# Opening of the first layer's mixer: tensor-engine warm-up, first value slab in plain fp32, reordered split products

A Trainium2 kernel in Tile, reviewed for correctness before it was run.

## The reference

~~~python
import math
import jax, jax.numpy as jnp
from jax import lax
import numpy as np
D_MODEL = 1024
BATCH = 1
SEQ = 256
DEPTH = 2
MLA_HEADS = 4
MLA_NOPE = 128
MLA_ROPE = 64
MLA_V = 128
MLA_Q_RANK = 384
MLA_KV_RANK = 256
ROPE_THETA = 10000.0
DIFF_HEADS = 4
DIFF_QK = 64
DIFF_V = 2 * DIFF_QK
MIX_WIDTH = MLA_HEADS * MLA_V + DIFF_HEADS * DIFF_V
IN_SIZES = (MLA_Q_RANK, MLA_KV_RANK, MLA_ROPE,
            DIFF_HEADS * 2 * DIFF_QK, DIFF_HEADS * 2 * DIFF_QK, DIFF_HEADS * DIFF_V)
IN_COLS = MLA_Q_RANK + MLA_KV_RANK + MLA_ROPE + 3 * DIFF_HEADS * 2 * DIFF_QK
NUM_BUCKETS = 32
MAX_DISTANCE = 128
D_FF_DENSE = 2816
N_EXPERTS = 8
TOP_K = 2
D_FF_EXPERT = 3584
N_DENSE = (DEPTH + 1) // 2
N_MOE = DEPTH // 2
DN_ALPHA = (2 * DEPTH) ** 0.25
DN_BETA = (8 * DEPTH) ** -0.25
BLOCK_Q = 128
kernel_name = "hybrid_mla_diffattn_deepnorm_moe"
def layer_norm(x, g, b, eps=1e-5):
    xf = x.astype(jnp.float32)
    mu = jnp.mean(xf, -1, keepdims=True)
    var = jnp.mean(jnp.square(xf - mu), -1, keepdims=True)
    return ((xf - mu) * lax.rsqrt(var + eps) * g.astype(jnp.float32) + b.astype(jnp.float32)).astype(x.dtype)
def rms_norm(x, g, eps):
    xf = x.astype(jnp.float32)
    return (xf * lax.rsqrt(jnp.mean(jnp.square(xf), -1, keepdims=True) + eps) * g.astype(jnp.float32)).astype(x.dtype)
def rope_tables(seq):
    pos = jnp.arange(seq, dtype=jnp.float32)
    inv = 1.0 / (ROPE_THETA ** (jnp.arange(0, MLA_ROPE, 2, dtype=jnp.float32) / MLA_ROPE))
    ang = pos[:, None] * inv[None, :]
    return jnp.cos(ang), jnp.sin(ang)
def apply_rope(x, cos, sin):
    xf = x.astype(jnp.float32)
    x1, x2 = jnp.split(xf, 2, axis=-1)
    return jnp.concatenate([x1 * cos - x2 * sin, x2 * cos + x1 * sin], -1).astype(x.dtype)
def t5_causal_bucket(n):
    max_exact = NUM_BUCKETS // 2
    nf = jnp.maximum(n, 1).astype(jnp.float32)
    large = max_exact + (jnp.log(nf / max_exact) / math.log(MAX_DISTANCE / max_exact)
                         * (NUM_BUCKETS - max_exact)).astype(jnp.int32)
    large = jnp.minimum(large, NUM_BUCKETS - 1)
    return jnp.where(n < max_exact, n, large)
def _block_positions(q0, seq):
    qpos = q0 + jnp.arange(BLOCK_Q)
    kpos = jnp.arange(seq)
    return qpos, kpos, kpos[None, :] <= qpos[:, None]
def mla_attention(q_nope, q_rope, k_nope, k_rope, v):
    b, s, h, dv = v.shape
    scale = (MLA_NOPE + MLA_ROPE) ** -0.5
    def block(q0):
        qn = lax.dynamic_slice_in_dim(q_nope, q0, BLOCK_Q, 1)
        qr = lax.dynamic_slice_in_dim(q_rope, q0, BLOCK_Q, 1)
        logits = (jnp.einsum('bqhd,bkhd->bhqk', qn, k_nope).astype(jnp.float32)
                  + jnp.einsum('bqhd,bkd->bhqk', qr, k_rope).astype(jnp.float32)) * scale
        _, _, mask = _block_positions(q0, s)
        p = jax.nn.softmax(jnp.where(mask, logits, -jnp.inf), axis=-1).astype(v.dtype)
        return jnp.einsum('bhqk,bkhd->bqhd', p, v)
    out = lax.map(block, jnp.arange(s // BLOCK_Q) * BLOCK_Q)
    return jnp.moveaxis(out, 0, 1).reshape(b, s, h, dv)
def diff_attention(q, k, v, bias_dist, lam):
    b, s, h, dv = v.shape
    scale = DIFF_QK ** -0.5
    def block(q0):
        qb = lax.dynamic_slice_in_dim(q, q0, BLOCK_Q, 1)
        logits = jnp.einsum('bqhcd,bkhcd->bhcqk', qb, k).astype(jnp.float32) * scale
        qpos, kpos, mask = _block_positions(q0, s)
        rel = jnp.maximum(qpos[:, None] - kpos[None, :], 0)
        bias = jnp.transpose(bias_dist[rel], (2, 0, 1))
        logits = jnp.where(mask, logits + bias[None, :, None], -jnp.inf)
        p = jax.nn.softmax(logits, axis=-1)
        a = (p[:, :, 0] - lam * p[:, :, 1]).astype(v.dtype)
        return jnp.einsum('bhqk,bkhd->bqhd', a, v)
    out = lax.map(block, jnp.arange(s // BLOCK_Q) * BLOCK_Q)
    return jnp.moveaxis(out, 0, 1).reshape(b, s, h, dv)
def hybrid_mixer(x, w_in, q_norm, kv_norm, w_uq, w_uk, w_uv, lam_params, diff_norm, w_o,
                 cos, sin, bias_dist, lambda_init):
    b, s, _ = x.shape
    h = x @ w_in
    splits, acc = [], 0
    for size in IN_SIZES[:-1]:
        acc += size
        splits.append(acc)
    c_q, c_kv, k_r, dq, dk, dv = jnp.split(h, splits, axis=-1)
    q = (rms_norm(c_q, q_norm, 1e-6) @ w_uq).reshape(b, s, MLA_HEADS, MLA_NOPE + MLA_ROPE)
    q_nope = q[..., :MLA_NOPE]
    q_rope = apply_rope(q[..., MLA_NOPE:], cos[None, :, None], sin[None, :, None])
    c_kv = rms_norm(c_kv, kv_norm, 1e-6)
    k_nope = (c_kv @ w_uk).reshape(b, s, MLA_HEADS, MLA_NOPE)
    v_mla = (c_kv @ w_uv).reshape(b, s, MLA_HEADS, MLA_V)
    k_rope = apply_rope(k_r, cos[None], sin[None])
    mla_out = mla_attention(q_nope, q_rope, k_nope, k_rope, v_mla).reshape(b, s, MLA_HEADS * MLA_V)
    lp = lam_params.astype(jnp.float32)
    lam = jnp.exp(jnp.sum(lp[0] * lp[1])) - jnp.exp(jnp.sum(lp[2] * lp[3])) + lambda_init
    dq = dq.reshape(b, s, DIFF_HEADS, 2, DIFF_QK)
    dk = dk.reshape(b, s, DIFF_HEADS, 2, DIFF_QK)
    dv = dv.reshape(b, s, DIFF_HEADS, DIFF_V)
    d_out = diff_attention(dq, dk, dv, bias_dist, lam)
    d_out = rms_norm(d_out, diff_norm, 1e-5) * (1.0 - lambda_init)
    merged = jnp.concatenate([mla_out, d_out.reshape(b, s, DIFF_HEADS * DIFF_V)], axis=-1)
    return merged @ w_o
def swiglu(x, wg, wu, wd):
    return (jax.nn.silu(x @ wg) * (x @ wu)) @ wd
def moe_swiglu(x, router, wg, wu, wd):
    b, s, d = x.shape
    xf = x.reshape(b * s, d)
    logits = (xf @ router).astype(jnp.float32)
    top_v, top_i = lax.top_k(logits, TOP_K)
    gates = jax.nn.softmax(top_v, axis=-1)
    dense_g = jnp.sum(jax.nn.one_hot(top_i, N_EXPERTS, dtype=jnp.float32) * gates[..., None], axis=1).astype(x.dtype)
    y = jnp.zeros_like(xf)
    for e in range(N_EXPERTS):
        y = y + dense_g[:, e:e + 1] * swiglu(xf, wg[e], wu[e], wd[e])
    return y.reshape(b, s, d)
def setup_inputs(seed: int = 0) -> dict:
    key = jax.random.key(seed)
    ks = jax.random.split(key, 24)
    def nrm(k, shape, scale):
        return jax.random.normal(k, shape, jnp.float32) * scale
    col_scale = jnp.concatenate([jnp.ones((IN_COLS - DIFF_HEADS * DIFF_V,), jnp.float32),
                                 jnp.full((DIFF_HEADS * DIFF_V,), DN_BETA, jnp.float32)])
    return {
        "x": nrm(ks[0], (BATCH, SEQ, D_MODEL), 1.0),
        "rel_bias": nrm(ks[1], (NUM_BUCKETS, DIFF_HEADS), 0.5),
        "w_in": nrm(ks[2], (DEPTH, D_MODEL, IN_COLS), D_MODEL ** -0.5) * col_scale,
        "mla_q_norm": 1.0 + nrm(ks[3], (DEPTH, MLA_Q_RANK), 0.02),
        "mla_kv_norm": 1.0 + nrm(ks[4], (DEPTH, MLA_KV_RANK), 0.02),
        "mla_w_uq": nrm(ks[5], (DEPTH, MLA_Q_RANK, MLA_HEADS * (MLA_NOPE + MLA_ROPE)), MLA_Q_RANK ** -0.5),
        "mla_w_uk": nrm(ks[6], (DEPTH, MLA_KV_RANK, MLA_HEADS * MLA_NOPE), MLA_KV_RANK ** -0.5),
        "mla_w_uv": nrm(ks[7], (DEPTH, MLA_KV_RANK, MLA_HEADS * MLA_V), MLA_KV_RANK ** -0.5 * DN_BETA),
        "diff_lambda": nrm(ks[8], (DEPTH, 4, DIFF_QK), 0.1),
        "diff_norm": 1.0 + nrm(ks[9], (DEPTH, DIFF_V), 0.02),
        "w_o": nrm(ks[10], (DEPTH, MIX_WIDTH, D_MODEL), MIX_WIDTH ** -0.5 * DN_BETA),
        "ln1_g": 1.0 + nrm(ks[11], (DEPTH, D_MODEL), 0.02),
        "ln1_b": nrm(ks[12], (DEPTH, D_MODEL), 0.02),
        "ln2_g": 1.0 + nrm(ks[13], (DEPTH, D_MODEL), 0.02),
        "ln2_b": nrm(ks[14], (DEPTH, D_MODEL), 0.02),
        "ffn_w_gate": nrm(ks[15], (N_DENSE, D_MODEL, D_FF_DENSE), D_MODEL ** -0.5 * DN_BETA),
        "ffn_w_up": nrm(ks[16], (N_DENSE, D_MODEL, D_FF_DENSE), D_MODEL ** -0.5 * DN_BETA),
        "ffn_w_down": nrm(ks[17], (N_DENSE, D_FF_DENSE, D_MODEL), D_FF_DENSE ** -0.5 * DN_BETA),
        "moe_router": nrm(ks[18], (N_MOE, D_MODEL, N_EXPERTS), D_MODEL ** -0.5),
        "moe_w_gate": nrm(ks[19], (N_MOE, N_EXPERTS, D_MODEL, D_FF_EXPERT), D_MODEL ** -0.5 * DN_BETA),
        "moe_w_up": nrm(ks[20], (N_MOE, N_EXPERTS, D_MODEL, D_FF_EXPERT), D_MODEL ** -0.5 * DN_BETA),
        "moe_w_down": nrm(ks[21], (N_MOE, N_EXPERTS, D_FF_EXPERT, D_MODEL), D_FF_EXPERT ** -0.5 * DN_BETA),
    }
def reference(x, rel_bias, w_in, mla_q_norm, mla_kv_norm, mla_w_uq, mla_w_uk, mla_w_uv,
              diff_lambda, diff_norm, w_o, ln1_g, ln1_b, ln2_g, ln2_b,
              ffn_w_gate, ffn_w_up, ffn_w_down, moe_router, moe_w_gate, moe_w_up, moe_w_down):
    seq = x.shape[1]
    cos, sin = rope_tables(seq)
    bias_dist = rel_bias.astype(jnp.float32)[t5_causal_bucket(jnp.arange(seq))]
    for l in range(DEPTH):
        lambda_init = 0.8 - 0.6 * math.exp(-0.3 * l)
        mix = hybrid_mixer(x, w_in[l], mla_q_norm[l], mla_kv_norm[l], mla_w_uq[l], mla_w_uk[l],
                           mla_w_uv[l], diff_lambda[l], diff_norm[l], w_o[l],
                           cos, sin, bias_dist, lambda_init)
        x = layer_norm(DN_ALPHA * x + mix, ln1_g[l], ln1_b[l])
        if l % 2 == 0:
            f = swiglu(x, ffn_w_gate[l // 2], ffn_w_up[l // 2], ffn_w_down[l // 2])
        else:
            f = moe_swiglu(x, moe_router[l // 2], moe_w_gate[l // 2], moe_w_up[l // 2], moe_w_down[l // 2])
        x = layer_norm(DN_ALPHA * x + f, ln2_g[l], ln2_b[l])
    return x
_drawn_inputs = setup_inputs
def setup_inputs(seed=0):
    import zlib
    import numpy as np
    out = dict(_drawn_inputs(seed))
    spreads = {}
    factors = {'mla_q_norm': 8.0, 'mla_kv_norm': 8.0, 'diff_lambda': 4.604, 'diff_norm': 8.0}
    for name, (base, spread) in spreads.items():
        noise = np.random.default_rng([zlib.crc32(name.encode()), seed]).standard_normal(out[name].shape)
        drawn = base * np.exp(spread * noise) if base else spread * noise
        out[name] = __import__('jax').numpy.asarray(drawn.astype(out[name].dtype))
    for name, factor in factors.items():
        out[name] = (out[name] * factor).astype(out[name].dtype)
    return out
~~~

## The kernel before

This version passed the check below.

Parts that the change does not touch are left out, as marked.

~~~python
import math
from contextlib import ExitStack, nullcontext
import numpy as np
import concourse.bass as bass
import concourse.bacc as bacc
import concourse.tile as tile
from concourse import mybir
from concourse.bass_utils import run_bass_kernel_spmd
from concourse.masks import make_identity
F32 = mybir.dt.float32
F32R = mybir.dt.float32r
BF16 = mybir.dt.bfloat16
I32 = mybir.dt.int32
AF = mybir.ActivationFunctionType
ALU = mybir.AluOpType
AX = mybir.AxisListType
PSUM = bass.MemoryType.PSUM
DRAM = bass.MemoryType.DRAM
P = 128
S = 256
D = 1024
KD = D // P
DEPTH = 2
HEADS = 4
NOPE, ROPE = 128, 64
QR, KVR = 384, 256
FF = 2816
E = 8
FE = 3584
RAW, RAW2 = 4, 2
ORDER = [3, 0, 1, 4, 5, 6, 7, 2]
BOUNDS = [32, 64, 96, 128, 160]
NBUCKET = 32
MAXDIST = 128
ALPHA = (2 * DEPTH) ** 0.25
NEG = -1.0e30
C_KV, C_KR, C_DQ, C_DK, C_DV = 384, 640, 704, 1216, 1728
_INS = ['x', 'rel_bias', 'w_in', 'mla_q_norm', 'mla_kv_norm', 'mla_w_uq', 'mla_w_uk', 'mla_w_uv',
        'diff_lambda', 'diff_norm', 'w_o', 'ln1_g', 'ln1_b', 'ln2_g', 'ln2_b',
        'ffn_w_gate', 'ffn_w_up', 'ffn_w_down', 'moe_router', 'moe_w_gate', 'moe_w_up', 'moe_w_down']
def constants():
    f = np.float32
    inv = (f(1.0) / (f(10000.0) ** (np.arange(0, ROPE, 2, dtype=f) / f(ROPE)))).astype(f)
    ang = (np.arange(S, dtype=f)[:, None] * inv[None, :]).astype(f)
    rope = np.stack([np.cos(ang), np.sin(ang)], axis=1).astype(f)
    n = np.arange(S)
# ... lines 47 to 59 left out
class Route:
    def __init__(self, nc, a, pool, n_experts):
        self.nc, self.pool, self.n = nc, pool, n_experts
        gp, dve = nc.gpsimd, nc.vector
        self.rt = pool.tile([P, KD, E], F32, name="rt")
        self.rt_dram = a['moe_router'][0].rearrange("(k p) e -> p k e", p=P)
        self.iota = pool.tile([P, S], BF16, name="iota")
        gp.iota(self.iota, pattern=[[1, S]], base=0, channel_multiplier=0, allow_small_or_imprecise_dtypes=True)
        self.oh = pool.tile([P, 2, P], F32, name="oh")
    def fetch(self):
        self.nc.gpsimd.dma_start(self.rt, self.rt_dram)
    def logits(self, ps_pool, xT, ident, tmp):
        nc, gp, self.tmp = self.nc, self.nc.gpsimd, tmp
        dve, act, pe = nc.vector, nc.scalar, nc.tensor
        self.tri = tmp.tile([P, 2, P], BF16, name="tri")
# ... lines 75 to 77 left out
        self.low = tmp.tile([P, E, E], F32, name="low")
# ... lines 79 to 81 left out
        rh = tmp.tile([P, KD, E], F32R, name="rth")
        rl = tmp.tile([P, KD, E], F32R, name="rtl")
        act.activation(rh, self.rt, AF.Copy)
        dve.tensor_sub(rl, self.rt, rh.bitcast(F32))
        ps = ps_pool.tile([P, 512], F32, name="tr")
        n = 0
        for l, r in ((rl, xT[0]), (rh, xT[0]), (rh, xT[1])):
            for k in range(KD):
                pe.matmul(ps[:E, :S], l[:, k], r[:, :, k], start=n == 0, stop=n == 3 * KD - 1)
                n += 1
        lt = tmp.tile([E, S], F32, name="lt")
        dve.tensor_copy(lt, ps[:E, :S])
        tp = ps_pool.tile([P, 512], F32, name="tr")
        for t in range(2):
            pe.transpose(tp[:, t * E:(t + 1) * E], lt[:, t * P:(t + 1) * P], ident[:E, :E])
        self.lg = tmp.tile([P, 2, E], F32, name="lg")
        dve.tensor_copy(self.lg.rearrange("p t e -> p (t e)"), tp[:, :2 * E])
    def choose(self):
        pool, dve, lg = self.pool, self.nc.vector, self.lg
        cmp = self.tmp.tile([P, 2, E, E], F32, name="cmp")
        eq = self.tmp.tile([P, 2, E, E], F32, name="eq")
        rank = self.tmp.tile([P, 2, E], F32, name="rank")
        self.maskf = pool.tile([P, 2, E], F32, name="maskf")
        self.maskb = pool.tile([P, 2, E], BF16, name="maskb")
# ... lines 106 to 112 left out
        dve.tensor_reduce(rank.rearrange("p t e -> p (t e)"), cmp.rearrange("p t i j -> p (t i) j"),
                          axis=AX.X, op=ALU.add)
        dve.tensor_scalar(self.maskb, rank, 1.5, None, op0=ALU.is_lt)
        dve.tensor_scalar(self.maskf, rank, 1.5, None, op0=ALU.is_lt)
    def places(self, ps_pool):
        nc, pool, tri, maskb, lg = self.nc, self.pool, self.tri, self.maskb, self.lg
        dve, act, pe = nc.vector, nc.scalar, nc.tensor
        ps = ps_pool.tile([P, 512], F32, name="tr")
        pe.matmul(ps[:, 0:E], tri[:, 0], maskb[:, 0], start=True, stop=True)
        pe.matmul(ps[:, E:2 * E], tri[:, 1], maskb[:, 0], start=True, stop=False)
        pe.matmul(ps[:, E:2 * E], tri[:, 0], maskb[:, 1], start=False, stop=True)
        pe.matmul(ps[:, 2 * E:3 * E], tri[:, 1], maskb[:, 0], start=True, stop=False)
        pe.matmul(ps[:, 2 * E:3 * E], tri[:, 1], maskb[:, 1], start=False, stop=True)
        self.pos = pool.tile([P, 2, E], F32, name="pos")
        dve.tensor_copy(self.pos.rearrange("p t e -> p (t e)"), ps[:, :2 * E])
        kf = self.tmp.tile([P, E], F32, name="kf")
        self.kind = pool.tile([P, E], I32, name="kind")
        count = ps[:, 2 * E:3 * E]
        dve.tensor_scalar(kf, count, BOUNDS[0] + 0.5, None, op0=ALU.is_gt)
        for b in BOUNDS[1:]:
            dve.scalar_tensor_tensor(kf, count, b + 0.5, kf, op0=ALU.is_gt, op1=ALU.add)
        dve.tensor_copy(self.kind, kf)
        nv = self.tmp.tile([P, 4], F32, name="nv")
        self.gate = gate = pool.tile([P, 2, E], F32, name="gate")
        dve.tensor_reduce(nv[:, :2], lg, axis=AX.X, op=ALU.max, negate=True)
        for t in range(2):
            act.activation(gate[:, t], lg[:, t], AF.Exp, bias=nv[:, t:t + 1])
# ... lines 140 to 142 left out
        for t in range(2):
            dve.tensor_scalar(gate[:, t], gate[:, t], nv[:, 2 + t:3 + t], None, op0=ALU.mult)
    def kinds(self):
        return [self.nc.values_load(self.kind[0:1, e:e + 1], min_val=0, max_val=len(BOUNDS)) for e in range(self.n)]
def body(ctx, nc, tc, a, out, n_experts=E):
    sync, act, dve, pool, pe = nc.sync, nc.scalar, nc.vector, nc.gpsimd, nc.tensor
    const = ctx.enter_context(tc.tile_pool(name="const", bufs=1))
    raw = ctx.enter_context(tc.tile_pool(name="raw", bufs=RAW))
    dram = ctx.enter_context(tc.tile_pool(name="dram", bufs=1, space=DRAM))
    ident = const.tile([P, P], F32, name="ident")
    make_identity(nc, ident)
    neghalf = const.tile([P, 8], F32, name="neghalf")
    pool.memset(neghalf, -0.5)
    x_sb = const.tile([P, 2, D], F32, name="x_sb")
# ... lines 157 to 159 left out
    def piece(src, parts=1):
        k, n = src.shape[1], src.shape[2]
        t = raw.tile([P, 4096], F32, name="piece")
# ... lines 163 to 169 left out
    ps_acc = ctx.enter_context(tc.tile_pool(name="ps_acc", bufs=4, space=PSUM))
    ps_mm = ctx.enter_context(tc.tile_pool(name="ps_mm", bufs=2, space=PSUM))
    ps_tr = ctx.enter_context(tc.tile_pool(name="ps_tr", bufs=2, space=PSUM))
    hd = const.tile([P, 2, 512], F32, name="hd")
    route = Route(nc, a, const, n_experts)
    attn = ExitStack()
    units = attn.enter_context(tc.tile_pool(name="units", bufs=1))
    pre = attn.enter_context(tc.tile_pool(name="pre", bufs=1))
    edge = ctx.enter_context(tc.tile_pool(name="edge", bufs=1, side="right"))
    with tc.tile_pool(name="split", bufs=4, side="right") as sp, \
            tc.tile_pool(name="work", bufs=1, side="right") as wk:
        for t in range(2):
            load(x_sb[:, t], a['x'][0, t * P:(t + 1) * P])
        rope = pre.tile([P, 2, 2, 32], F32, name="rope")
        buck = pre.tile([NBUCKET + 1, 2 * S], F32, name="cT0")
        relb = pre.tile([NBUCKET + 1, HEADS], F32, name="relb")
        lamp = pre.tile([P, DEPTH, 4, 64], F32, name="aT1")
        gq = pre.tile([P, DEPTH, 3], F32, name="gq")
        gkv = pre.tile([P, DEPTH, 2], F32, name="gkv")
        gd = pre.tile([P, DEPTH], F32, name="gd")
        bias = pre.tile([P, HEADS, S], F32, name="bias")
        mask = pre.tile([P, S], F32, name="mask")
        neglam = pre.tile([P, DEPTH], F32, name="neglam")
# ... lines 193 to 196 left out
        def small_operands():
# ... lines 198 to 200 left out
            sync.dma_start(rope, a['c_rope'].rearrange("(t p) c d -> p t c d", p=P))
            with nc.allow_non_contiguous_dma(reason="a few hundred norm weights"):
                sync.dma_start(gq, a['mla_q_norm'].rearrange("l (k p) -> p l k", p=P))
                sync.dma_start(gkv, a['mla_kv_norm'].rearrange("l (k p) -> p l k", p=P))
                sync.dma_start(gd, a['diff_norm'].rearrange("l p -> p l"))
        def bias_tables():
            tabp = ps_tr.tile([P, 512], F32, name="tr")
            pe.matmul(tabp[:HEADS], relb, buck, start=True, stop=True)
            tab = pre.tile([HEADS, 2 * S], F32, name="cT1")
            dve.tensor_copy(tab, tabp[:HEADS])
            tabd = dram.tile([HEADS, 2 * S], F32, name="tabd")
            pool.dma_start(tabd, tab)
            shifted = pre.tile([P, HEADS, S], F32, name="aT0")
            pool.dma_start(shifted, bass.AP(tensor=tabd.tensor, offset=tabd.offset,
                                            ap=[[1, P], [2 * S, HEADS], [1, S]]))
            return shifted
        def bias_flipped(shifted):
            flip = pre.tile([P, P], F32, name="do")
# ... lines 219 to 221 left out
            for hp in range(2):
                fl = ps_tr.tile([P, 512], F32, name="tr")
                pe.matmul(fl, flip, shifted[:, 2 * hp:2 * hp + 2].rearrange("p h n -> p (h n)"),
                          start=True, stop=True)
                dve.tensor_copy(bias[:, 2 * hp:2 * hp + 2], fl.rearrange("p (h n) -> p h n", h=2))
            lam = wk.tile([P, DEPTH, 2], F32, name="ss")
            lprod = pre.tile([P, DEPTH * 2, 64], F32, name="ropet")
# ... lines 229 to 233 left out
            for l in range(DEPTH):
                li = 0.8 - 0.6 * math.exp(-0.3 * l)
                dve.tensor_scalar(neglam[:, l:l + 1], neglam[:, l:l + 1], -li, None, op0=ALU.add)
                dve.tensor_scalar(gd[:, l:l + 1], gd[:, l:l + 1], 1.0 - li, None, op0=ALU.mult)
        norm = []
        def split_into(h, lo, src, after=None):
            hi = act.activation(h, src, AF.Copy)
            with tc.issue_after(after.ins) if after else nullcontext():
                return hi, dve.tensor_sub(lo, src, h.bitcast(F32))
        def split(src, after=None):
            k, n = src.shape[1], src.shape[2]
            h = sp.tile([P, 1024], F32R, name="wh")
            lo = sp.tile([P, 1024], F32R, name="wl")
            hv = h[:, :k * n].rearrange("p (a b) -> p a b", b=n)
            lv = lo[:, :k * n].rearrange("p (a b) -> p a b", b=n)
            split_into(hv, lv, src, after or (norm[-1] if norm else None))
            return hv, lv
        def edge_halves():
            e = edge.tile([P, 2048], F32, name="half")
            return e[:, :D], e[:, D:]
        def early_split(src, parts):
            pair = [p_.rearrange("p (a b) -> p a b", b=src.shape[2]).bitcast(F32R) for p_ in parts]
            split_into(*pair, src)
            return pair
        UNITS = ["qT", "kT", "v", "L0", "L1a", "L1b", "cq", "rk"]
        def unit(name):
            return units.tile([P, 1024], F32, name=name)
        def split_units(srcs):
            out_ = []
            for i, src in enumerate(srcs):
                pair = [unit(UNITS[2 * i + j])[:, :].rearrange("p (a b) -> p a b", b=src.shape[2]).bitcast(F32R)
                        for j in range(2)]
                split_into(*pair, src)
                out_.append(tuple(pair))
            return out_
        def mm3(ps, lt, rt, start, stop):
            pe.matmul(ps, lt[1], rt[0], start=start, stop=False)
            pe.matmul(ps, lt[0], rt[0], start=False, stop=False)
            pe.matmul(ps, lt[0], rt[1], start=False, stop=stop)
        def products(parts):
            for ps, lt, rt, start, stop in parts:
                pe.matmul(ps, lt[0], rt[0], start=start, stop=False)
                pe.matmul(ps, lt[0], rt[1], start=False, stop=False)
            for ps, lt, rt, start, stop in parts:
                pe.matmul(ps, lt[1], rt[0], start=False, stop=stop)
        def at(pair, *idx):
            return tuple(p[idx] for p in pair)
        ALL = slice(None)
        TS = [slice(t * P, (t + 1) * P) for t in range(2)]
        xT = [wk.tile([P, 2, KD, P], F32R, name=n) for n in ("xTh", "xTl")]
        mT = xT
        def to_xT(t, ps_pool=ps_tr, tag="tr"):
            for q in range(2):
                tp = ps_pool.tile([P, 512], F32, name=tag)
                for j in range(4):
                    k = 4 * q + j
                    pe.transpose(tp[:, j * P:(j + 1) * P], x_sb[:, t, k * P:(k + 1) * P], ident)
                last = split_into(*at(xT, ALL, t, slice(4 * q, 4 * q + 4)), tp.rearrange("p (k n) -> p k n", k=4))
            return last
        def power(dst, src, n):
            pool.tensor_tensor(dst, src, neghalf[:, :n], ALU.pow)
        def gain_bias(g, b, l):
            gt, bt = edge_halves()
            pool.dma_start(gt, bcast(a[g][l]))
            pool.dma_start(bt, bcast(a[b][l]))
            return gt, bt
        def layer_norm(t, gb, src):
            st = wk.tile([P, 2, 6], F32, name="st", bufs=2)
            for hf in range(2):
                z = x_sb[:, t, hf * 512:(hf + 1) * 512]
                dve.scalar_tensor_tensor(z, z, ALPHA, src[hf], op0=ALU.mult, op1=ALU.add)
                dve.bn_stats(st[:, hf], z)
            mv = wk.tile([P, 2], F32, name="mv", bufs=2)
            rs = wk.tile([P, 1], F32, name="rs", bufs=2)
            dve.bn_aggr(mv, st)
            dve.tensor_scalar(mv[:, 1:2], mv[:, 1:2], 1e-5, None, op0=ALU.add)
            power(rs, mv[:, 1:2], 1)
            for hf in range(2):
                hs = slice(hf * 512, (hf + 1) * 512)
                z = x_sb[:, t, hs]
                dve.scalar_tensor_tensor(z, z, mv[:, 0:1], gb[0][:, hs], op0=ALU.subtract, op1=ALU.mult)
                last = dve.scalar_tensor_tensor(z, z, rs, gb[1][:, hs], op0=ALU.mult, op1=ALU.add)
            return last
        def proj_T(pc, n, evac):
            for m in range(n):
                w = split(pc[:, :, m * P:(m + 1) * P])
                ps = ps_mm.tile([P, 512], F32, name="mm")
                for k in range(KD):
                    mm3(ps[:, :S], at(w, ALL, k), at(xT, ALL, ALL, k), k == 0, k == KD - 1)
                evac(m, ps[:, :S])
        def proj(pc, lT, kt, evac):
            ks, n = pc.shape[1], pc.shape[2]
            pss = [ps_acc.tile([P, 512], F32, name="acc") for _ in range(2)]
            for k0 in range(0, ks, 2):
                kn = min(2, ks - k0)
                w = split(pc[:, k0:k0 + kn])
                for k in range(k0, k0 + kn):
                    for t in range(2):
                        mm3(pss[t][:, :n], at(lT, ALL, t, kt + k), at(w, ALL, k - k0), k == 0, k == ks - 1)
            for t in range(2):
                evac(t, pss[t][:, :n])
        def bank(i):
            return ps_acc.tile([P, 512], F32, name="acc") if i // 2 % 2 else ps_mm.tile([P, 512], F32, name="mm")
        def copy_to(dst):
            return lambda i, ps: act.activation(dst[:, i], ps, AF.Copy)
        def out_proj(pss, lT, w, wk0, k, t, first, last):
            for hf in range(2):
                mm3(pss[t][hf], at(lT, ALL, t, k), at(w, ALL, wk0, slice(hf * 512, (hf + 1) * 512)), first, last)
        def mixer(l, begin):
            w_in = rows(a['w_in'][l])
            pdv = piece(w_in[:, :, C_DV:], 4)
            pkv = piece(w_in[:, :, C_KV:C_DQ], 2)
            if l == 0:
                small_operands()
            pcq = piece(w_in[:, :, :C_KV])
            pukv = raw.tile([P, 4096], F32, name="piece")
            puk = load(pukv[:, :1024].rearrange("p (k n) -> p k n", k=2), rows(a['mla_w_uk'][l]))
            puv = load(pukv[:, 1024:2048].rearrange("p (k n) -> p k n", k=2), rows(a['mla_w_uv'][l]))
            pdq = piece(w_in[:, :, C_DQ:C_DK])
            pdk = piece(w_in[:, :, C_DK:C_DV])
            puq = piece(rows(a['mla_w_uq'][l]))
            w_o = rows(a['w_o'][l])
            pwo = {1: piece(w_o[:, 4:8]), 0: piece(w_o[:, 0:4])}
            dv = pre.tile([P, 2, 512], F32, name="dv")
            slabs = [pdv[:, k:k + 2] for k in range(0, KD, 2)]
            ps = [ps_mm.tile([P, 512], F32, name="mm") for _ in range(2)]
            def values(t, k):
                return ps[t], at(xT, ALL, t, k), at(wdv[k // 2], ALL, k % 2), k == 0, k == KD - 1
            if l == 0:
                begin(0)
                last = begin(1, ps_acc, "acc")
                with tc.issue_after(last[0].ins), tc.issue_after(last[1].ins):
                    wdv = split_units(slabs)
                for k in range(KD):
                    for t in range(2):
                        mm3(*values(t, k))
            else:
                wdv = split_units(slabs)
                for t in range(2):
                    begin(t)
                    products([values(t, k) for k in range(KD)])
            for t in range(2):
                act.activation(dv[:, t], ps[t], AF.Copy)
            if l == 0:
                shifted = bias_tables()
            cT = [pre.tile([P, 2, 5, P], F32, name=f"cT{j}").bitcast(F32R) for j in range(2)]
            cq = unit("cq")[:, :2 * QR].rearrange("p (t n) -> p t n", t=2)
            ck = pre.tile([P, 2, KVR], F32, name="ck")
            ss = wk.tile([P, 4], F32, name="ss")
            rk = unit("rk")
            qrT = rk[:, :512].rearrange("p (j n) -> p j n", j=2)
            krT = rk[:, 512:768]
            def rotate(dst, src, t, n):
                c = rope[:, t, 0].unsqueeze(1).to_broadcast([P, n, 32])
                s = rope[:, t, 1].unsqueeze(1).to_broadcast([P, n, 32])
                tmp = pre.tile([P, 4, 2, 32], F32, name="ropet")
                sv = src.rearrange("p n (two d) -> p n two d", two=2)
                dv_ = dst.rearrange("p n (two d) -> p n two d", two=2)
                for hf in range(2):
                    dve.tensor_mul(dv_[:, :, hf], sv[:, :, hf], c)
                    dve.tensor_mul(tmp[:, :n, hf], sv[:, :, 1 - hf], s)
                dve.tensor_sub(dv_[:, :, 0], dv_[:, :, 0], tmp[:, :n, 0])
                dve.tensor_add(dv_[:, :, 1], dv_[:, :, 1], tmp[:, :n, 1])
            raw_c = [None] * 4
            def square_sum(i0, dst, n):
                def f(t, ps):
# ... lines 400 to 405 left out
            wuv = early_split(puv, [pre.tile([P, 1024], F32, name=f"aT{j}") for j in range(2)])
            dve.tensor_scalar(ss[:, :2], ss[:, :2], 1.0 / QR, 1e-6, op0=ALU.mult, op1=ALU.add)
            dve.tensor_scalar(ss[:, 2:], ss[:, 2:], 1.0 / KVR, 1e-6, op0=ALU.mult, op1=ALU.add)
            power(ss, ss, 4)
            dqT = unit("qT").rearrange("p (h n) -> p h n", h=HEADS)
            dkT = unit("kT").rearrange("p (h n) -> p h n", h=HEADS)
            proj_T(pdq, HEADS, copy_to(dqT))
            krr = pre.tile([P, 2, 2, 64], F32, name="qr")
            for t in range(2):
                dve.tensor_scalar(cq[:, t], raw_c[t], ss[:, t:t + 1], None, op0=ALU.mult)
                dve.tensor_scalar(ck[:, t, :KVR], raw_c[2 + t][:, :KVR], ss[:, 2 + t:3 + t], None, op0=ALU.mult)
                for j0, n, src, g in ((0, 3, cq, gq), (3, 2, ck, gkv)):
                    tp = ps_tr.tile([P, 512], F32, name="tr")
                    for j in range(n):
                        pe.transpose(tp[:, j * P:(j + 1) * P], src[:, t, j * P:(j + 1) * P], ident)
                    for j in range(n):
                        gj = g[:, l, j:j + 1]
                        act.activation(cT[0][:, t, j0 + j], tp[:, j * P:(j + 1) * P], AF.Copy, scale=gj)
                        dve.scalar_tensor_tensor(cT[1][:, t, j0 + j], tp[:, j * P:(j + 1) * P], gj,
                                                 cT[0][:, t, j0 + j].bitcast(F32), op0=ALU.mult, op1=ALU.subtract)
                rotate(krr[:, t, 0:1], raw_c[2 + t][:, KVR:].unsqueeze(1), t, 1)
                dve.tensor_copy(krr[:, t, 1], krr[:, t, 0])
                tp = ps_tr.tile([P, 512], F32, name="tr")
                pe.transpose(tp[:, :P], krr[:, t].rearrange("p a b -> p (a b)"), ident)
                dve.tensor_copy(krT[:, TS[t]], tp[:, :P])
            proj_T(pdk, HEADS, copy_to(dkT))
            if l == 0:
                bias_flipped(shifted)
            def transposed(src, dst, i):
                for kt in range(i + 1):
                    tp = ps_tr.tile([P, 512], F32, name="tr")
                    for h in range(HEADS):
                        pe.transpose(tp[:, h * P:(h + 1) * P], src[:, h, kt * P:(kt + 1) * P], ident)
                    act.activation(dst[kt][:, :, TS[i]], tp.rearrange("p (h n) -> p h n", h=HEADS), AF.Copy)
            def softmax(L):
                nm = wk.tile([P, 4], F32, name="nm", bufs=4)
                sm = wk.tile([P, 4], F32, name="sm", bufs=4)
                dve.tensor_reduce(nm, L, axis=AX.X, op=ALU.max, negate=True)
                for h in range(HEADS):
                    act.activation(L[:, h], L[:, h], AF.Exp, bias=nm[:, h:h + 1], accum_out=sm[:, h:h + 1])
                dve.reciprocal(sm, sm)
                return sm
            def query(h):
                w = split(puq[:, :, h * 192:h * 192 + P])
                ps = bank(h)
                for k in range(3):
                    mm3(ps[:, :S], at(w, ALL, k), at(cT, ALL, ALL, k), k == 0, k == 2)
                act.activation(qnT[:, h], ps[:, :S], AF.Copy)
            diff_L = []
            for i in range(2):
                kn = (i + 1) * P
                off = (1 - i) * P
                if i == 0:
                    L0 = unit("L0").rearrange("p (c h n) -> p c h n", c=2, h=HEADS)
                    L = [L0[:, c] for c in range(2)]
                else:
                    L = [unit(n).rearrange("p (h n) -> p h n", h=HEADS) for n in ("L1a", "L1b")]
                for hp in range(2):
                    pss = [bank(2 * hp) for _ in range(2)]
                    for hh in range(2):
                        for c in range(2):
                            h, cs = 2 * hp + hh, slice(c * 64, (c + 1) * 64)
                            pe.matmul(pss[c][:, hh * S:hh * S + kn], dqT[cs, h, TS[i]], dkT[cs, h, :kn],
                                      start=True, stop=True)
                    for c in range(2):
                        dve.scalar_tensor_tensor(
# ... lines 472 to 476 left out
                else:
                    qnT = unit("qT").rearrange("p (h n) -> p h n", h=HEADS)
                    query(0)
                    query(1)
# ... lines 481 to 483 left out
                    s0 = softmax(L[0])
                dve.tensor_scalar(s1, s1, neglam[:, l:l + 1], None, op0=ALU.mult)
                for h in range(HEADS):
                    hs = slice(h, h + 1)
                    dve.tensor_scalar(L[1][:, h], L[1][:, h], s1[:, hs], None, op0=ALU.mult)
                    dve.scalar_tensor_tensor(L[0][:, h], L[0][:, h], s0[:, hs], L[1][:, h],
                                             op0=ALU.mult, op1=ALU.add)
                diff_L.append(L)
            knT = unit("kT").rearrange("p (h n) -> p h n", h=HEADS)
            v = unit("v").rearrange("p (t n) -> p t n", t=2)
            wr = [sp.tile([P, 1024], F32R, name=n)[:, :768].rearrange("p (k h d) -> p k h d", k=3, h=HEADS)
                  for n in ("wh", "wl")]
# ... lines 496 to 498 left out
            for t in range(2):
                ps = ps_acc.tile([P, 512], F32, name="acc")
                for k in range(3):
                    mm3(ps[:, :S], at(cT, ALL, t, k),
                        tuple(w_[:, k].rearrange("p h d -> p (h d)") for w_ in wr), k == 0, k == 2)
                qr = pre.tile([P, HEADS, 64], F32, name="qr")
                rotate(qr, ps[:, :S].rearrange("p (h d) -> p h d", h=HEADS), t, HEADS)
                tp = ps_tr.tile([P, 512], F32, name="tr")
                for j in range(2):
                    pe.transpose(tp[:, j * P:(j + 1) * P],
                                 qr[:, 2 * j:2 * j + 2].rearrange("p h d -> p (h d)"), ident)
                dve.tensor_copy(qrT[:, :, TS[t]], tp[:, :S].rearrange("p (j n) -> p j n", j=2))
            for h in range(HEADS):
                hs = slice(h * P, (h + 1) * P)
                ps = bank(h)
                for k in range(2):
                    mm3(ps[:, :S], at(wuk, ALL, k, hs), at(cT, ALL, ALL, 3 + k), k == 0, k == 1)
                act.activation(knT[:, h], ps[:, :S], AF.Copy)
            for t in range(2):
                ps = ps_acc.tile([P, 512], F32, name="acc")
                for k in range(2):
                    mm3(ps, at(cT, ALL, t, 3 + k), at(wuv, ALL, k), k == 0, k == 1)
                act.activation(v[:, t], ps, AF.Copy)
            aT = [pre.tile([P, HEADS, S], F32, name=f"aT{kt}") for kt in range(2)]
            for i in range(2):
                transposed(diff_L[i][0], aT, i)
                ps = ps_acc.tile([P, 512], F32, name="acc")
# ... lines 526 to 529 left out
                o = pre.tile([P, HEADS, P], F32, name="do")
                pv = ps.rearrange("p (h d) -> p h d", h=HEADS)
                sq = wk.tile([P, 4], F32, name="sq", bufs=2)
# ... lines 533 to 536 left out
                for h in range(HEADS):
                    scaled = dve.tensor_scalar(o[:, h], pv[:, h], sq[:, h:h + 1], None, op0=ALU.mult)
                if i == 0:
                    first_scaled = scaled
                tp = ps_tr.tile([P, 512], F32, name="tr")
                for h in range(HEADS):
                    pe.transpose(tp[:, h * P:(h + 1) * P], o[:, h], ident)
                tv = tp.rearrange("p (h n) -> p h n", h=HEADS)
                act.activation(mT[0][:, i, 4:], tv, AF.Copy, scale=gd[:, l:l + 1])
                dve.scalar_tensor_tensor(mT[1][:, i, 4:], tv, gd[:, l:l + 1], mT[0][:, i, 4:].bitcast(F32),
                                         op0=ALU.mult, op1=ALU.subtract)
            mla_L = []
            for i in range(2):
                kn = (i + 1) * P
                off = (1 - i) * P
                L = diff_L[i][1]
                pss = [ps_mm.tile([P, 512], F32, name="mm") for _ in range(2)]
                for hp in range(2):
                    os = [pss[hh][:, hp * S:hp * S + kn] for hh in range(2)]
                    for hh in range(2):
                        h = 2 * hp + hh
                        pe.matmul(os[hh], qnT[:, h, TS[i]], knT[:, h, :kn], start=True, stop=False)
                    for hh in range(2):
                        rs = slice(hh * 64, (hh + 1) * 64)
                        pe.matmul(os[hh], qrT[rs, hp, TS[i]], krT[rs, :kn], start=False, stop=True)
                for hh in range(2):
                    dve.scalar_tensor_tensor(
# ... lines 564 to 568 left out
                for h in range(HEADS):
                    dve.tensor_scalar(L[:, h], L[:, h], sm[:, h:h + 1], None, op0=ALU.mult)
                mla_L.append(L)
            gb = gain_bias('ln1_g', 'ln1_b', l)
            pss = [[ps_acc.tile([P, 512], F32, name="acc") for _ in range(2)] for _ in range(2)]
            def latent_values(i):
                ps = ps_mm.tile([P, 512], F32, name="mm")
# ... lines 576 to 580 left out
            for k in range(4):
                w = split(pwo[1][:, k:k + 1], first_scaled)
                for t in range(2):
                    out_proj(pss, mT, w, 0, 4 + k, t, k == 0, False)
                if k < 2:
                    transposed(mla_L[k], aT, k)
# ... lines 587 to 589 left out
            for t in range(2):
                for k in range(4):
                    out_proj(pss, mT, w[k], 0, k, t, False, k == 3)
            def finish(t):
                norm.append(layer_norm(t, gb, pss[t]))
                to_xT(t)
            return finish
        def dense_ffn(l, begin):
# ... lines 598 to 600 left out
            chunks = [(0, 2)] + [(c0, 4) for c0 in range(2, nf, 4)]
            pss = None
            for c0, cn in chunks:
                cs = slice(c0 * P, (c0 + cn) * P)
                pc = [piece(w[:, :, cs]) for w in (wg, wu)]
                pd = piece(wd[:, c0:c0 + cn])
                hT = [pre.tile([P, 2, 4, P], F32, name=f"aT{j}").bitcast(F32R) for j in range(2)]
                if c0 == 0:
                    w = split_units([p_[:, k:k + 4] for p_ in pc for k in (0, 4)])
                    pst = [[p_.tile([P, 512], F32, name=n) for _ in range(2)] for p_, n in ((ps_mm, "mm"), (ps_acc, "acc"))]
                    for t in range(2):
                        begin(t)
                        ps = pst[t]
                        products([(ps[m][:, :S], at(xT, ALL, t, k), at(w[2 * m + k // 4], ALL, k % 4),
                                   k == 0, k == KD - 1) for m in range(2) for k in range(KD)])
                    for t in range(2):
                        ps = pst[t]
                        sg = wk.tile([P, S], F32, name="sg", bufs=2)
                        act.activation(sg, ps[0][:, :S], AF.Silu)
                        dve.tensor_mul(sg, sg, ps[1][:, :S])
                        tp = ps_tr.tile([P, 512], F32, name="tr")
# ... lines 622 to 624 left out
                    pss = [[ps_acc.tile([P, 512], F32, name="acc") for _ in range(2)] for _ in range(2)]
                else:
                    for j in range(cn):
                        ps = ps_mm.tile([P, 512], F32, name="mm")
# ... lines 629 to 632 left out
                        sg = wk.tile([P, S], F32, name="sg", bufs=2)
# ... lines 634 to 655 left out
        raw2 = ctx.enter_context(tc.tile_pool(name="raw2", bufs=RAW2))
        gate = ExitStack()
        units = gate.enter_context(tc.tile_pool(name="gate", bufs=1))
        tmp = gate.enter_context(tc.tile_pool(name="route", bufs=1))
# ... lines 660 to 671 left out
        ps = [[p_.tile([P, 512], F32, name=n) for _ in range(2)] for p_, n in ((ps_mm, "mm"), (ps_acc, "acc"))]
# ... lines 673 to 683 left out
        raw3 = ctx.enter_context(tc.tile_pool(name="raw3", bufs=2))
    moe(ctx, nc, tc, a, out, (raw, raw2, raw3, edge), x_sb, hd, route, ident, neghalf, (ps_acc, ps_mm, ps_tr), n_experts)
def moe(ctx, nc, tc, a, out, raws, x_sb, hd, route, ident, neghalf, psums, n_experts):
    sync, act, dve, pool, pe = nc.sync, nc.scalar, nc.vector, nc.gpsimd, nc.tensor
    ps_acc, ps_mm, ps_tr = psums
    sp = ctx.enter_context(tc.tile_pool(name="msplit", bufs=3))
    mc = ctx.enter_context(tc.tile_pool(name="mconst", bufs=1))
    wk = ctx.enter_context(tc.tile_pool(name="mwork", bufs=1))
# ... lines 692 to 694 left out
    acc = mc.tile([P, 2, D], F32, name="acc")
    iota, pos, gate = route.iota, route.pos, route.gate
    HS = [slice(0, 512), slice(512, D)]
    def bank(kind):
        p_, n = {"mm": (ps_mm, "mm"), "acc": (ps_acc, "acc"), "tr": (ps_tr, "tr")}[kind]
        return p_.tile([P, 512], F32, name=n)
# ... lines 701 to 712 left out
    pieces = [pool_.tile([P, 4096], F32, name="piece") for pool_ in (raw, raw, raw2, raw2, raw, raw, raw3, raw3)]
    halves = [p_[:, n * 2048:(n + 1) * 2048] for p_ in pieces for n in range(2)] + [edge.tile([P, 2048], F32, name="half")]
# ... lines 715 to 737 left out
    latest = {}
    def picked(src, oh, j0, kind="tr"):
        tp = bank(kind)
        for j in range(4):
# ... lines 742 to 763 left out
    def whole(tag, n=1024, pool_=wk):
        return pool_.tile([P, n], F32, name=tag)
    def part(tag, pool_=wk):
        return pool_.tile([P, 1024], F32R, name=tag)
    oh = route.oh
    backs = [mc.tile([P, S], F32, name=f"sc{n}") for n in range(2)]
    def scatter(sc, n, total, last=False):
        for t in range(2):
            for hf in range(2):
# ... lines 773 to 782 left out
    def split(src):
# ... lines 784 to 786 left out
        return h, lo
    def mm3(ps, lt, rt, start, stop):
        pe.matmul(ps, lt[1], rt[0], start=start, stop=False)
        pe.matmul(ps, lt[0], rt[0], start=False, stop=False)
        return pe.matmul(ps, lt[0], rt[1], start=False, stop=stop)
    class Part:
# ... lines 793 to 810 left out
        def tokens(self, k):
# ... lines 812 to 816 left out
            return self.x[:, k * P + self.off:k * P + self.off + self.n]
        def products(self, m, v, k0):
            w = v.shape[2] // self.g
            if k0 == 0:
# ... lines 821 to 865 left out
        def hidden(self, j):
# ... lines 867 to 875 left out
            return x if self.parts else x[0]
        def down(self, v, j0, first, last, cut=512):
            w = min(D // self.g, 512)
            for j in range(2):
# ... lines 880 to 906 left out
    A, ACC, TR = "mm", "acc", "tr"
    CLASSES = [[(32, 0, False, (A, A), 2)],
# ... lines 909 to 912 left out
               [(P, 0, True, (A, A), 2), (P, P, False, (TR, TR), 2)]]
    def pick(q, kind="tr"):
        (act.copy if q else dve.tensor_copy)(xg[:, q * 512:(q + 1) * 512], picked(x_sb, oh, 4 * q, kind))
    def pick_few(src, w, tmp, to):
# ... lines 917 to 943 left out
    def expert(i, cls, hT0, mine, sc2):
# ... lines 945 to 1029 left out
        if grouped:
# ... lines 1031 to 1033 left out
            for r in range(2):
                for t in range(2):
                    for hf in range(2):
# ... lines 1037 to 1040 left out
                        if r:
                            tc.add_manual_dep(ins.ins, fence.ins.name, mybir.DependencyInfo(
# ... lines 1043 to 1061 left out
    def last_norm(z, gb):
        o = out.rearrange("o (t p) d -> p (o t) d", p=P)
        sums = wk.tile([P, 8], F32, name="sums")
        for t in range(2):
            mv = wk.tile([P, 2], F32, name=f"mv{t}")
            rs = wk.tile([P, 1], F32, name=f"rs{t}")
            if t == 0:
                st = wk.tile([P, 2, 6], F32, name="st")
# ... lines 1070 to 1092 left out
    xg = mc.tile([P, 1024], F32, name="xg")
# ... lines 1094 to 1112 left out
def kernel(**inputs):
# ... lines 1114 to 1116 left out
    for name, v in {**given, **constants()}.items():
        arrays[f"in_{name}_dram"] = v
        aps[name] = nc.dram_tensor(f"in_{name}_dram", v.shape, mybir.dt.from_np(v.dtype), kind="ExternalInput").ap()
    out = nc.dram_tensor("out_0_dram", (1, S, D), F32, kind="ExternalOutput").ap()
# ... lines 1121 to 1125 left out
~~~

## The change

In layer 0 the tensor engine should already be running at full clock when the inputs arrive, so identity matmuls into a scratch PSUM bank come before the transposes of x. The first two contraction blocks of the value projection then run as plain fp32 matmuls on a whole copy of x transposed and on the raw weights, which avoids waiting for the hi/lo split of the first slab. The remaining three slabs are split as before, and their products are ordered so that those needing the low half of the weights come last. The bias-table matmul is queued behind this work.

~~~diff
--- before.py
+++ after.py
@@ -257,11 +257,11 @@
             return pair
         UNITS = ["qT", "kT", "v", "L0", "L1a", "L1b", "cq", "rk"]
         def unit(name):
             return units.tile([P, 1024], F32, name=name)
-        def split_units(srcs):
+        def split_units(srcs, first=0):
             out_ = []
-            for i, src in enumerate(srcs):
+            for i, src in enumerate(srcs, first):
                 pair = [unit(UNITS[2 * i + j])[:, :].rearrange("p (a b) -> p a b", b=src.shape[2]).bitcast(F32R)
                         for j in range(2)]
                 split_into(*pair, src)
                 out_.append(tuple(pair))
@@ -281,14 +281,16 @@
         ALL = slice(None)
         TS = [slice(t * P, (t + 1) * P) for t in range(2)]
         xT = [wk.tile([P, 2, KD, P], F32R, name=n) for n in ("xTh", "xTl")]
         mT = xT
-        def to_xT(t, ps_pool=ps_tr, tag="tr"):
+        def to_xT(t, ps_pool=ps_tr, tag="tr", whole=None):
             for q in range(2):
                 tp = ps_pool.tile([P, 512], F32, name=tag)
                 for j in range(4):
                     k = 4 * q + j
                     pe.transpose(tp[:, j * P:(j + 1) * P], x_sb[:, t, k * P:(k + 1) * P], ident)
+                if q == 0 and whole is not None:
+                    dve.tensor_copy(whole, tp[:, :2 * P].rearrange("p (k n) -> p k n", k=2))
                 last = split_into(*at(xT, ALL, t, slice(4 * q, 4 * q + 4)), tp.rearrange("p (k n) -> p k n", k=4))
             return last
         def power(dst, src, n):
             pool.tensor_tensor(dst, src, neghalf[:, :n], ALU.pow)
@@ -359,24 +361,45 @@
             ps = [ps_mm.tile([P, 512], F32, name="mm") for _ in range(2)]
             def values(t, k):
                 return ps[t], at(xT, ALL, t, k), at(wdv[k // 2], ALL, k % 2), k == 0, k == KD - 1
             if l == 0:
-                begin(0)
-                last = begin(1, ps_acc, "acc")
+                awake = ps_acc.tile([P, 512], F32, name="acc")
+                for n in range(4):
+                    pe.matmul(awake[:, :P], ident, ident, start=True, stop=True)
+                idr = unit("kT").rearrange("p (r n) -> p r n", r=4)[:, :, :P].bitcast(F32R)
+                act.activation(idr[:, 0], ident, AF.Copy)
+                act.activation(idr[:, 1], ident, AF.Copy)
+                wide = unit("v").bitcast(F32R)
+                act.activation(wide[:, :P], ident, AF.Copy)
+                act.activation(wide[:, P:2 * P], ident, AF.Copy)
+                for n in range(12):
+                    up = pe.matmul(awake[:, :152], idr[:, n % 2], wide[:, :152], start=True, stop=True)
+                xf = unit("qT")[:, :512].rearrange("p (t k n) -> p t k n", t=2, k=2)
+                with tc.issue_after(up.ins):
+                    begin(0, whole=xf[:, 0])
+                    last = begin(1, ps_acc, "acc", xf[:, 1])
+                for k in range(2):
+                    for t in range(2):
+                        pe.matmul(ps[t], xf[:, t, k], pdv[:, k], start=k == 0, stop=False)
                 with tc.issue_after(last[0].ins), tc.issue_after(last[1].ins):
-                    wdv = split_units(slabs)
-                for k in range(KD):
-                    for t in range(2):
-                        mm3(*values(t, k))
+                    wdv = [None] + split_units(slabs[1:], 1)
+                for k0 in range(2, KD, 2):
+                    parts = [values(t, k) for k in range(k0, k0 + 2) for t in range(2)]
+                    for o, lt, rt, _, _ in parts:
+                        pe.matmul(o, lt[1], rt[0], start=False, stop=False)
+                        pe.matmul(o, lt[0], rt[0], start=False, stop=False)
+                    for o, lt, rt, _, stop in parts:
+                        latest = pe.matmul(o, lt[0], rt[1], start=False, stop=stop)
             else:
                 wdv = split_units(slabs)
                 for t in range(2):
                     begin(t)
                     products([values(t, k) for k in range(KD)])
             for t in range(2):
                 act.activation(dv[:, t], ps[t], AF.Copy)
             if l == 0:
-                shifted = bias_tables()
+                with tc.issue_after(latest.ins):
+                    shifted = bias_tables()
             cT = [pre.tile([P, 2, 5, P], F32, name=f"cT{j}").bitcast(F32R) for j in range(2)]
             cq = unit("cq")[:, :2 * QR].rearrange("p (t n) -> p t n", t=2)
             ck = pre.tile([P, 2, KVR], F32, name="ck")
             ss = wk.tile([P, 4], F32, name="ss")
~~~

## The check

The check is the build for the chip, then a run in the instruction-level simulator with its race detector on. The run must end, and the outputs must be finite and agree with the reference within bounds. The ways it can end:

A. it passes
B. a data race: two accesses to the same memory (SBUF, PSUM or DRAM) that nothing orders, a PSUM bank conflict among them
C. a semaphore race: a wait that different increments can meet, or an increment or clear that is not ordered with a wait and can change what the wait sees
D. deadlock or hang: instructions wait on each other for ever, whether the build finds the cycle, the simulator stops, or the run times out
E. NaN or inf turns up in an output or on the way
F. wrong values: finite, but they differ from the reference by more than the check allows
G. a read of memory that was never written or still holds another tile's data, or an access out of bounds
H. the build refuses the kernel: no space, an operand or instruction that the hardware rules do not allow, or a check of the builder such as low-precision accumulation
I. the chip stops the program with an error

## The review, before the run

**Slots of `units` (bufs=1).** `split_units(slabs[1:], 1)` enumerates i = 1, 2, 3, so the pairs are ("v","L0"), ("L1a","L1b") and ("cq","rk"). "qT" and "kT" are free for `xf` and `idr`. Only "v" is used twice in the opening: `wide` first, then the high half of slab 1. The second tile's first write waits for the release of `wide`, that is, for the twelve warm-up matmuls. Those depend only on `ident` and ACT copies, so no cycle forms. `dqT` and `dkT` take "qT" and "kT" later, after the readers of `xf` and `idr`. `wdv = [None] + ...` keeps `wdv[k // 2]` right for k = 2..7, and index 0 is never used.

**PSUM slots.** `awake` takes one of the four "acc" slots and `begin(1, ps_acc, "acc", xf[:, 1])` takes two more, three in all. Later users wait for ordinary releases. `begin(0)` uses the two "tr" slots, and `ps` holds the two "mm" slots. `awake` is written and never read, which is harmless.

**Accumulation groups.** Each `ps[t]` has its own bank. It starts at `start=k == 0` with the fp32 product, and everything afterwards passes `start=False`. In the last trip (k0 = 6) `parts` runs (6,0), (6,1), (7,0), (7,1). The only `stop=True` for each t is on the k = 7 hi·lo product, which is the last write to that bank. The copy into `dv` follows it. fp32 and fp32r matmuls both write fp32 into PSUM, so mixing them in one group keeps the sum.

**Completeness of the sum.** Blocks 0 and 1 come from `xf[:, t, k]` times `pdv[:, k]`. Blocks 2 to 7 get lo·hi, hi·hi and hi·lo once each. This is the old set of products, with two blocks made more exact.

**Layout and written bytes.** For q = 0 the first 256 columns of `tp` hold blocks k = 0 and 1. The copy views them as [P, 2, 128], matching `xf[:, t]`. `wide` is written in columns 0..255 and read in 0..151. `idr[:, 0]` and `idr[:, 1]` are both fully written before use.

**Two readers of one PSUM bank.** This place deserves the least trust. `dve.tensor_copy(whole, tp[...])` and the ACT copy in `split_into` read the same bank with no data dependency between them. The Trainium skill's PSUM page says two different engines on one bank and quadrant collide, even when both only read. The tile framework orders same-bank pairs within a tile, however. The passing version already has the pattern: in the `cT` loop, ACT's copy of block j+1 and DVE's subtraction of block j read one `tp` with nothing else ordering them. Closed.

**Order edges.** `tc.issue_after(up.ins)` puts the PE transposes behind the warm-up, and the warm-up needs nothing from them. `tc.issue_after(latest.ins)` puts the bias-table matmul behind the last value product. Nothing before `latest` needs `tabp` or a later "tr" tile, and the value products do not read the bias tables. No cycle.

**Operand rules.** Every fp32r operand is produced by an instruction with an F32R output: `idr`, `wide`, `xT` and the split units. The fp32 matmuls have F32 on both sides. Moving widths are 128, 152 and 512, all within one bank. The bitcast of `idr` keeps the element size and a unit inner step. No new tag or larger tile appears, so SBUF and PSUM space is unchanged.

**Raw weights.** `pdv` is now also read by PE. Its release waits for those matmuls, and the reads depend on the DMA of the first part.

**Python scope.** `latest` and `up` are set and used only under `l == 0`. The dense layer's call keeps `first=0`. Other callers of `to_xT` shown leave `whole=None`. The layer-0 `begin` must be `to_xT` itself, which its existing arguments and return value support, although that call lies in an omitted part.

Chances: A 0.90, B 0.02, C 0.01, D 0.02, E 0.005, F 0.015, G 0.01, H 0.015, I 0.005.

Forecast: A

## The result

The version passed the check. It also gave the right result on a Trainium2 chip.

## Why

The build, the simulator run with its race detector, the comparison and a Trainium2 run all went through. The reasons below come from reading the code. No run with one of them removed is shown, so every "would have" here is not run.

**Sum in `ps[t]`.** Each `ps[t]` is one "mm" bank. Its group is opened by `pe.matmul(ps[t], xf[:, t, k], pdv[:, k], start=k == 0, stop=False)` at k = 0. The product for k = 1 adds to it. From block 2 on, the loop discards the start flag from `values` with `_` and writes `start=False`. `stop` is true only for k = 7, on the hi·lo product, which is the bank's last write. The three products lo·hi, hi·hi and hi·lo occur once for each of blocks 2 to 7, and blocks 0 and 1 occur once in plain fp32. A `start=True` on the first split product would have cleared the written-bits of the bank. On a chip, blocks 0 and 1 would then have been overwritten, which gives finite wrong values.

**Slot "v".** In code order `wide = unit("v")` comes first, and the high half of slab 1 takes the same tag later in `split_units(slabs[1:], 1)`. The later tile's first write waits for the readers of `wide`, which are the twelve matmuls ending in `up`. Those matmuls need only the copies of `ident`, so they never wait for the slab. A warm-up that read the high or the low half of slab 1 would have closed a cycle.

**Slots "qT" and "kT".** `first=1` makes the pairs ("v","L0"), ("L1a","L1b") and ("cq","rk"), so the split does not touch `xf` or `idr`. Starting at 0 would by reading still be ordered by slot release. It would make slab 1 wait for the matmuls on `xf` and `idr`, and slab 2 for those on `wide`. `dqT` and `dkT` reuse the two tags later and wait for the same readers.

**Index of the slabs.** The list is shifted by `[None] + ...`, so `wdv[k // 2]` gives slab 1 for k = 2. Without the `None`, k = 2 would have multiplied block 2 of x by the weights of block 4, and k = 6 would have indexed past the end of a three-entry list while building.

**Two engines on one `tp` bank.** `dve.tensor_copy(whole, ...)` and ACT's copy in `split_into` both only read, so no data dependency orders them. The framework serialises same-bank pairs within a tile. The version that passed before already had ACT and DVE reading one `tp` in the `cT` loop.

**Order edges.** The PE part of both `begin` calls goes after `up`, and the bias-table matmul goes after `latest`. Neither target depends on what is placed behind it. An edge from the value products to something that needs `tabp` would have closed a cycle.

**Written bytes and slots.** `wide` is written in columns 0 to 255 and read in 0 to 151. Both used parts of `idr` are written before the loop. `awake` and the two tiles of `begin(1, ps_acc, "acc", ...)` make three of four "acc" slots.

**Not settled.** The evidence does not say whether the warm-up saves time. It does not show how near the error is to the bound, or whether the two reads of `tp` would collide if nothing ordered them.

## On a chip

The Trainium skill's PSUM page says that DVE and ACT reading one bank at the same time raises an error, even for two reads. The one chip run shown gave the right result, which agrees with the framework's ordering of same-bank accesses but does not prove it. Whether the sixteen warm-up matmuls get the array to full clock in time rests on nothing shown.

## The review in hindsight

The forecast was right. The deciding step was the paragraph on two readers of one PSUM bank. It named the new pair of reads of one PSUM bank by two engines that no data dependency orders, and closed it by the framework's same-bank ordering and by the pattern in the `cT` loop of the passing version.

The count of the accumulation group was as important: it followed `start` and `stop` through k0 = 6 and found a single closing write per bank.

The slot trace of "v" placed `wide` before slab 1 and checked that the warm-up needs nothing from the slab, which is what rules out a deadlock there.

One point was left resting on an omitted line, that the layer-0 `begin` accepts `whole`. The review said so, and the build passing settles it. No real flaw is visible.

## What to carry to other kernels

When part of an accumulation is moved to a new opening loop, follow the start and stop flags of each bank from first to last write and count every product once. When a scratch tile borrows a tag with one slot, list the tag's tiles in code order and check that the earlier tile's readers need nothing from the later one. When a second engine begins to read a PSUM tile, find what orders the two reads, because the Trainium skill's PSUM page counts read against read as a collision.
